# A change to a kernel

A Trainium2 kernel in raw Bass. Each change is traced through the code before it is run; then its result is given, and at the end why.

## The inputs

From the reference program:

~~~python
D_MODEL = 1024
BATCH = 1
SEQ = 1024
DEPTH = 1
N_META = 16
CHUNK = 128
Q_BLOCK = 128
PAD = CHUNK - N_META
D_SSD = 2 * D_MODEL
SSD_HEAD_DIM = 64
H_SSD = D_SSD // SSD_HEAD_DIM
SSD_GROUPS = 4
D_STATE = 128
CONV_K = 4
CONV_DIM = D_SSD + 2 * SSD_GROUPS * D_STATE
H_ATT = 16
ATT_HEAD_DIM = 64
D_ATT = H_ATT * ATT_HEAD_DIM
N_COLS = D_SSD + CONV_DIM + H_SSD + D_ATT + 3 * D_ATT + H_ATT + 2 * D_MODEL
EPS = 1e-6
PLE_DIM = 256
HEAD_DIM = 64
DIFF_HEADS = 4
DIFF_QK = 2 * HEAD_DIM
DIFF_V = 2 * HEAD_DIM
DIFF_WIDTH = DIFF_HEADS * DIFF_V
DIL_HEADS = 8
DIL_WIDTH = DIL_HEADS * HEAD_DIM
DIL_PATTERNS = ((128, 1), (512, 4), (2048, 16))
MIX_WIDTH = DIFF_WIDTH + DIL_WIDTH
NORM_EPS = 1e-6
MASK_VALUE = -1e30
IN_SPLIT_SIZES = (
    DIFF_HEADS * DIFF_QK,
    DIFF_HEADS * DIFF_QK,
    DIFF_WIDTH,
    DIL_WIDTH,
    DIL_WIDTH,
    DIL_WIDTH,
    MIX_WIDTH,
)
IN_WIDTH = sum(IN_SPLIT_SIZES)
_drawn_inputs = setup_inputs
def setup_inputs(seed=0):
    out = dict(first_inputs(seed))
    for name, value in second_inputs(seed + 1).items():
        if name != "x":
            out[name + "_2"] = value
    return out
def setup_inputs(seed=0):
    import zlib
    import numpy as np
    out = dict(_drawn_inputs(seed))
    spreads = {}
    factors = {'mix_norm_g_2': 6.635,
     'diff_q_norm_g_2': 8.0,
     'diff_k_norm_g_2': 8.0,
     'lambda_q1_2': 6.07,
     'lambda_k1_2': 4.399,
     'lambda_k2_2': 3.909,
     'diff_sub_norm_g_2': 8.0,
     'dil_q_norm_g_2': 8.0,
     'dil_k_norm_g_2': 8.0,
     'ple_norm_g_2': 8.0}
    for name, (base, spread) in spreads.items():
        noise = np.random.default_rng([zlib.crc32(name.encode()), seed]).standard_normal(out[name].shape)
        drawn = base * np.exp(spread * noise) if base else spread * noise
        out[name] = __import__('jax').numpy.asarray(drawn.astype(out[name].dtype))
    for name, factor in factors.items():
        out[name] = (out[name] * factor).astype(out[name].dtype)
    return out
~~~

## The kernel

This version passes the check below. Parts that the changes do not touch are left out, as marked.

~~~python
import concourse.bass as bass
from concourse import mybir
from contextlib import ExitStack
import math
F32 = mybir.dt.float32
F32R = mybir.dt.float32r
BF16 = mybir.dt.bfloat16
ALU = mybir.AluOpType
ACT = mybir.ActivationFunctionType
P = 128
D = 1024
T = 1024
META = 16
L = META + T
KT = D // P
CH = T // P
GROUPS, HG = 4, 8
# ... lines 18 to 21 left out
THIRDS = [(0, 348), (348, 696), (696, 1040)]
HALVES = [(META, META + 512), (META + 512, L)]
# ... lines 24 to 50 left out
def gemm_k(nc, out, w_hi, w_lo, a_hi, a_lo, k, kk=KT):
    nc.tensor.matmul(out, w_hi[:, k], a_hi, start=(k == 0), stop=False)
    nc.tensor.matmul(out, w_hi[:, k], a_lo, start=False, stop=False)
    return nc.tensor.matmul(out, w_lo[:, k], a_hi, start=False, stop=(k == kk - 1))
# ... lines 55 to 58 left out
        last = nc.tensor.matmul(out, w_lo[:, k], a_hi(k), start=False, stop=(k == kk - 1 and final))
# ... lines 60 to 63 left out
class Weights:
    def __init__(self, nc, ctx, name, raw_slots=4):
        self.nc, self.R = nc, raw_slots
        self.raw = ctx.enter_context(nc.sbuf_tensor(name + "_raw", [P, raw_slots, KT, P], F32))
        self.hi = ctx.enter_context(nc.sbuf_tensor(name + "_hi", [P, 2, KT, P], F32R))
        self.lo = ctx.enter_context(nc.sbuf_tensor(name + "_lo", [P, 2, KT, P], F32R))
# ... lines 70 to 96 left out
def norm_phase(nc, K, name, xT, cols, pieces, gain, u_hi, u_lo):
    C = cols
    with ExitStack() as ctx:
        sq = ctx.enter_context(nc.sbuf_tensor(name + "_sq", [P, 2, C], F32))
        rs = ctx.enter_context(nc.sbuf_tensor(name + "_rs", [P, C], F32))
# ... lines 102 to 104 left out
        squared, summed, rooted, inverted = s("_squared"), s("_summed"), s("_rooted"), s("_inverted")
        scaled, hi_ok, lo_ok = s("_scaled"), s("_hi"), s("_lo")
        block = ctx.enter_context(nc.Block())
        ps = K.psum
        @block.scalar
        def _(act):
# ... lines 111 to 115 left out
            for j, (a, b) in enumerate(pieces):
                nc.scalar.activation(rt[:, a:b], ps[:, 512 * j:512 * j + b - a], ACT.Sqrt, scale=1.0 / D,
                                     bias=K.eps[:, 0:1]).then_inc(rooted, 1)
# ... lines 119 to 145 left out
def load_phase(nc, K, xT):
    with ExitStack() as ctx:
# ... lines 148 to 151 left out
        turned, copied = s("x_turned"), s("x_copied")
        ms = s("eps_set")
        block = ctx.enter_context(nc.Block())
        ps = K.psum
# ... lines 156 to 191 left out
        def _(act):
            for c in range(CH + 1):
                a, b = chunk_cols(c)
                for h in range(2):
                    u = 2 * c + h
                    act.wait_ge(turned, u + 1)
                    bank = ps[:, 512 * (u % 4):512 * (u % 4) + 512].rearrange("p (f n) -> p f n", f=4)
                    nc.scalar.activation(xT[:, 4 * h:4 * h + 4, a:b], bank[:, :, 0:b - a], ACT.Copy).then_inc(copied, 1)
def small_phase(nc, K, u_hi, u_lo, sm):
    NCH = CH + 1
    with ExitStack() as ctx:
# ... lines 203 to 220 left out
        ps = K.psum
# ... lines 222 to 270 left out
        def _(dve):
# ... lines 272 to 284 left out
            tt, ts = nc.vector.tensor_tensor, nc.vector.tensor_scalar
# ... lines 286 to 317 left out
                nc.vector.tensor_copy(sm[:, g, 2], B["sp"][:, :, h])
                ch.link(tt(sm[:, g, 3], alast[:, :, h], acs[:, :, h], ALU.subtract))
            ch.link(nc.vector.memset(onesL[:, 0:1], 1.0))
def ssd_phase(nc, K, u_hi, u_lo, sm):
    NCH, NP = CH + 1, 6 * 3
    with ExitStack() as ctx:
        sb = lambda n, sh, dt=F32: ctx.enter_context(nc.sbuf_tensor(n, sh, dt))
        W = Weights(nc, ctx, "ws", 2)
# ... lines 326 to 336 left out
        par = sb("conv_par", [P, GROUPS, 38])
        s = lambda n: semaphore(nc, ctx, "s1_" + n)
        par_in, small_ok = s("par_in"), s("small_ok")
# ... lines 340 to 346 left out
        u_ok, sq_ok, norm_sum, rooted, yf_ok, stored = s("u"), s("sq"), s("normsum"), s("rooted"), s("yf"), s("stored")
        dchain = s("dve_chain")
        block = ctx.enter_context(nc.Block())
        ps = K.psum
        bank = lambda n, w=512: ps[:, 512 * n:512 * n + w]
# ... lines 352 to 471 left out
        def _(act):
            act.sem_inc(rooted, 2)
            with act.Fori(0, GROUPS) as g:
# ... lines 475 to 498 left out
                for h in range(2):
                    nc.scalar.activation(rms[:, 512 * h:512 * (h + 1)], bank(2 + h), ACT.Sqrt, scale=1.0 / 512,
                                         bias=K.eps[:, 0:1]).then_inc(rooted, 1)
# ... lines 502 to 505 left out
        def _(dve):
# ... lines 507 to 509 left out
            with dve.Fori(0, GROUPS) as g:
                ch = Chain(dve, dchain, 1 + 6 * 3 + 7 + 1, g)
                tt, stt = nc.vector.tensor_tensor, nc.vector.scalar_tensor_tensor
# ... lines 513 to 601 left out
        W = Weights(nc, ctx, "wo1", 4)
# ... lines 603 to 609 left out
        ps = K.psum
# ... lines 611 to 674 left out
def fox_phase(nc, K, u_hi, u_lo):
    PAIRS = ATT_H // 2
    NB = 16
# ... lines 678 to 680 left out
    NG = len(groups)
# ... lines 682 to 684 left out
    units = [(0, a, b) for a, b in HALVES] + [(1, a, b) for a, b in THIRDS] + [(2, a, b) for a, b in THIRDS] + \
            [(3, a, b) for a, b in HALVES]
    NU, USES, PER = len(units), len(units) + 3, len(units) + 5
    items = [(u, k) for u in range(NU) for k in range(KT)] + [(NU + m, 0) for m in range(3)]
    share = lambda x: items[len(items) * x // NG:len(items) * (x + 1) // NG]
    with ExitStack() as ctx:
        sb = lambda n, sh, dt=F32: ctx.enter_context(nc.sbuf_tensor(n, sh, dt))
        W = Weights(nc, ctx, "wf", 2)
        qT, kT, vT, zT = sb("f_qT", [P, 2, T]), sb("f_kT", [P, 2, L]), sb("f_vT", [P, L]), sb("f_zT", [P, 2, T])
        vtok = sb("f_v", [P, 2, CH + 1, P])
        ncb = sb("f_decay", [P, 2, 2, L])
        S = sb("f_scores", [P, 3, L])
        pt = sb("f_pT", [P, 2, 4, P])
        otok = sb("f_o", [P, CH, P])
        yt = sb("f_y", [P, T])
        mx, nm, ls, rl = (sb(n, [P, 2, NB]) for n in ("f_max", "f_negmax", "f_sum", "f_rsum"))
        s = lambda n: semaphore(nc, ctx, "f_" + n)
        nc_in = [s("decay_in0"), s("decay_in1")]
        mm6, free6, carried = s("bank6_full"), s("bank6_free"), s("carried")
        qk_ok, ttr_ok, neg_ok, exp_ok = s("qk"), s("biased"), s("negmax"), s("exp")
        turned, copy_dve, copy_act, pv_ok = s("turned"), s("copy_dve"), s("copy_act"), s("pv")
        rl_ok, o_ok, z_ok, stored = s("rl"), s("o"), s("z"), s("stored")
        block = ctx.enter_context(nc.Block())
        ps = K.psum
        sbase = lambda i: 0 if i % 2 else 1536
        TB, FB, OB = 2560, 3072, 3584
# ... lines 711 to 817 left out
        def _(act):
            act.sem_inc(free6, 1)
            def empty6(p, r, u):
                act.wait_ge(mm6, p * PER + u + 1)
                if u < NU:
# ... lines 823 to 825 left out
                    dst = [qT[:, r, a - META:b - META], kT[:, r, a:b], vT[:, a:b], zT[:, r, a - META:b - META]][t]
# ... lines 827 to 867 left out
        def _(dve):
# ... lines 869 to 872 left out
            def biased(p, r, b):
                j, i = step[b]
                n = keys(i)
                if b == 0:
                    dve.wait_ge(nc_in[r], p * 16 + 32 - 16 * r)
                dve.wait_ge(qk_ok, p * NB + b + 1)
                dve.wait_ge(turned, p * NG + last_of[b - 3] + 1 - (NG if b < 3 else 0) + NG)
                dve.sem_inc(carried, 1)
                nc.vector.tensor_tensor_reduce(out=S[:, b % 3, 0:n], in0=ps[:, sbase(i):sbase(i) + n], in1=ncb[:, r, j, 0:n],
                                               scale=0.125, scalar=-3e38, op0=ALU.add, op1=ALU.max,
                                               accum_out=mx[:, r, b:b + 1]).then_inc(ttr_ok, 1)
                dve.wait_ge(ttr_ok, p * NB + 2 * NB + b + 1)
                nc.vector.tensor_scalar(nm[:, r, b:b + 1], mx[:, r, b:b + 1], -1.0, None, ALU.mult).then_inc(neg_ok, 1)
            def one(p, r, more):
# ... lines 887 to 903 left out
                for hf in range(2):
                    dve.wait_ge(mm6, p * PER + PER + (USES if more else 0) + hf + 1)
                    nc.vector.tensor_tensor(yt[:, 512 * hf:512 * (hf + 1)], ps[:, FB:FB + 512],
                                            zT[:, r, 512 * hf:512 * (hf + 1)], ALU.mult).then_inc(free6, 1)
            def output(p, r, b):
                j, i = step[b]
                dve.wait_ge(exp_ok, p * NB + b + 1)
                nc.vector.reciprocal(rl[:, r, b:b + 1], ls[:, r, b:b + 1]).then_inc(rl_ok, 1)
                dve.wait_ge(rl_ok, p * NB + b + 1)
                dve.wait_ge(pv_ok, p * NG + last_of[b] + 1)
                nc.vector.tensor_scalar(otok[:, i, 64 * j:64 * j + 64], ps[:, OB:OB + 64], rl[:, r, b:b + 1], None,
                                        ALU.mult).then_inc(o_ok, 1)
# ... lines 916 to 918 left out
def merge_phase(nc, K, u_hi, u_lo):
    with ExitStack() as ctx:
        sb = lambda n, sh, dt=F32: ctx.enter_context(nc.sbuf_tensor(n, sh, dt))
        W = Weights(nc, ctx, "wm", 3)
# ... lines 923 to 926 left out
        bias = sb("m_bias", [P, 2 * KT])
# ... lines 928 to 932 left out
        ps = K.psum
# ... lines 934 to 941 left out
        def _(sp):
            W.credits_raw(sp)
            sp.dma_start(bias[:, :], K.d["gate_bias"]).then_inc(b_in, 16)
# ... lines 945 to 953 left out
        def _(pe):
            W.credits_used(pe)
            with pe.Fori(0, 4) as g:
                for q in range(2):
                    for n in range(3):
# ... lines 959 to 965 left out
                        wl, wh = W.lo[:, (3 * q + n) % 2], W.hi[:, (3 * q + n) % 2]
                        for h in range(2):
                            if n < 2:
                                act_hi = lambda k: u_hi[:, k, META + 512 * h:META + 512 * (h + 1)]
                                act_lo = lambda k: u_lo[:, k, META + 512 * h:META + 512 * (h + 1)]
# ... lines 971 to 975 left out
                        pe.sem_inc(W.used, 1)
        @block.scalar
        def _(act):
            act.sem_inc(sig_ok, 4)
# ... lines 980 to 982 left out
            for k in range(KT):
                act.wait_ge(y_in[k % 2], 16 * (k // 2 + 1))
                nc.scalar.activation(y_hi[:, k], raw[:, k % 2], ACT.Copy).then_inc(hi_ok, 1)
# ... lines 986 to 989 left out
            for f in range(KT):
                for n in range(2):
                    for h in range(2):
# ... lines 993 to 995 left out
                        nc.scalar.activation((sa if n else sg)[:, 512 * h:512 * (h + 1)], ps[:, 1024 * n + 512 * h:1024 * n + 512 * (h + 1)],
                                             ACT.Sigmoid, bias=bias[:, KT * n + f:KT * n + f + 1]).then_inc(sig_ok, 1)
# ... lines 998 to 1003 left out
        def _(dve):
            dve.sem_inc(g2_ok, 2)
# ... lines 1006 to 1008 left out
            for f in range(KT):
                dve.wait_ge(p_in[f % 2], 16 * (f // 2 + 1))
                p = pssd[:, f % 2]
                for h in range(2):
                    c = slice(512 * h, 512 * (h + 1))
                    dve.wait_ge(sig_ok, 4 + 4 * f + h + 1)
                    nc.vector.tensor_tensor(p[:, c], p[:, c], sg[:, c], ALU.mult).then_inc(g1_ok, 1)
                for h in range(2):
                    c = slice(512 * h, 512 * (h + 1))
# ... lines 1018 to 1022 left out
                    last = nc.vector.tensor_tensor(p[:, c], p[:, c], sa[:, c], ALU.add)
                    last.then_inc(g2_ok, 1)
                dve.wait_ge(g2_ok, 2 * f + 4)
                dve.sem_inc(m_ok, 1)
def linear_phase(nc, K, name, src, w_src, dst, raw_slots=4):
    with ExitStack() as ctx:
        sb = lambda n, sh, dt=F32: ctx.enter_context(nc.sbuf_tensor(name + n, sh, dt))
        W = Weights(nc, ctx, name + "w", raw_slots)
# ... lines 1031 to 1035 left out
        ps = K.psum
# ... lines 1037 to 1052 left out
        def _(pe):
            W.credits_used(pe)
            pe.wait_ge(lo_ok, KT)
            for f in range(KT):
                W.wait(pe, 0, 8, f)
                for h in range(2):
# ... lines 1059 to 1061 left out
                    gemm(nc, ps[:, 512 * (u % 8):512 * (u % 8 + 1)], W.hi[:, f % 2], W.lo[:, f % 2],
                         lambda k: a_hi[:, k, 512 * h:512 * (h + 1)], lambda k: a_lo[:, k, 512 * h:512 * (h + 1)]).then_inc(unit, 1)
                pe.wait_ge(unit, 2 * f + 2)
                pe.sem_inc(W.used, 1)
        @block.scalar
        def _(act):
            for k in range(KT):
                act.wait_ge(a_in[k % 4], 16 * (k // 4 + 1))
                nc.scalar.activation(a_hi[:, k], raw[:, k % 4], ACT.Copy).then_inc(hi_ok, 1)
            for u in range(2 * KT):
                act.wait_ge(unit, u + 1)
                nc.scalar.activation(dst[:, u // 2, 512 * (u % 2):512 * (u % 2 + 1)], ps[:, 512 * (u % 8):512 * (u % 8 + 1)],
                                     ACT.Copy).then_inc(copied, 1)
# ... lines 1075 to 1079 left out
def residual_phase(nc, K, o, gain, xr):
    with ExitStack() as ctx:
        sb = lambda n, sh, dt=F32: ctx.enter_context(nc.sbuf_tensor(n, sh, dt))
        sq, rs = sb("r_sq", [P, 2, T]), sb("r_rs", [P, T])
        s = lambda n: semaphore(nc, ctx, "r_" + n)
        x_in, squared, summed, rooted, inv, scaled, added = (s(n) for n in ["xin", "squared", "summed", "rooted", "inv", "scaled", "added"])
        block = ctx.enter_context(nc.Block())
        ps = K.psum
# ... lines 1088 to 1091 left out
        def _(act):
            for k in range(KT):
                if k >= 2:
                    act.wait_ge(summed, k - 1)
                nc.scalar.activation(sq[:, k % 2], o[:, k], ACT.Square).then_inc(squared, 1)
            act.wait_ge(summed, KT)
            for h in range(2):
                nc.scalar.activation(rs[:, 512 * h:512 * (h + 1)], ps[:, 512 * h:512 * (h + 1)], ACT.Sqrt, scale=1.0 / D,
                                     bias=K.eps[:, 0:1]).then_inc(rooted, 1)
        @block.tensor
        def _(pe):
            for k in range(KT):
                pe.wait_ge(squared, k + 1)
                for h in range(2):
                    last = nc.tensor.matmul(ps[:, 512 * h:512 * (h + 1)], K.ones[:, :], sq[:, k % 2, 512 * h:512 * (h + 1)],
                                            start=(k == 0), stop=(k == KT - 1))
                last.then_inc(summed, 1)
        @block.vector
        def _(dve):
            dve.wait_ge(rooted, 2)
            nc.vector.reciprocal(rs[:, :], rs[:, :]).then_inc(inv, 1)
            dve.wait_ge(inv, 1)
            for k in range(KT):
                nc.vector.scalar_tensor_tensor(o[:, k], o[:, k], gain[:, k:k + 1], rs[:, :], ALU.mult, ALU.mult).then_inc(scaled, 1)
            dve.wait_ge(x_in, 16)
            for k in range(KT):
                dve.wait_ge(scaled, k + 1)
                nc.vector.tensor_tensor(xr[:, k], xr[:, k], o[:, k], ALU.add).then_inc(added, 1)
def mixer_phase(nc, K, name, dil, u_hi, u_lo):
    NPASS, NB, NI = 4, 16, 8
    step = [(b // 8, b % 8) for b in range(NB)] if dil else [(b % 2, b // 2) for b in range(NB)]
    LEN = 2 * T - P
    NT = NB if dil else NI
    SPR = NB // NT
    NS = 3 if dil else 4
    VW = 64 if dil else P
    NG = 2 * NT
# ... lines 1129 to 1140 stand in the diff
    with ExitStack() as ctx:
        sb = lambda n, sh, dt=F32: ctx.enter_context(nc.sbuf_tensor(name + n, sh, dt))
        W = Weights(nc, ctx, name + "w", 2)
        qk = sb("_qk", [P, 2, 2, T])
        vT, zT = sb("_vT", [P, T]), sb("_zT", [P, 2, T])
        vtok = sb("_v", [P, 2, CH, P])
        dist = sb("_dist", [P, LEN])
        count = sb("_count", [P, LEN]) if dil else None
        bias = sb("_bias", [P, LEN])
        slopes, par = sb("_slopes", [P, 8]), sb("_par", [P, 3])
        S = sb("_scores", [P, NS, T])
        sq = sb("_sq", [P, 2, 512])
        pt = sb("_pT", [P, 2, 4, P])
        otok = sb("_o", [P, CH, P])
        osq = sb("_osq", [P, P])
# ... lines 1156 to 1173 stand in the diff
            else:
                eng.wait_ge(copy_dve, p * n_dve + x - sum(by_act[:x]) + 1)
        @block.sync
        def _(sp):
            W.credits_raw(sp)
            sp.dma_start(dist[:, :], K.d["dist"]).then_inc(par_in, 16)
            if dil:
                sp.dma_start(count[:, :], K.d["count"]).then_inc(par_in, 16)
# ... lines 1182 to 1188 stand in the diff
                    if n == 2 and p >= 2:
                        store(p - 2)
                    W.load(sp, p, 4, n, w_src[p, n])
            store(NPASS - 2)
            store(NPASS - 1)
            for r in range(2):
                sp.wait_ge(stored[r], 16 * NPASS // 2 + 16)
        @block.gpsimd
        def _(pool):
            with pool.Fori(0, NPASS) as h:
                for n in range(4):
                    W.split(pool, h, 4, n)
        @block.tensor
        def _(pe):
# ... lines 1203 to 1228 stand in the diff
                if b == 0:
                    pe.wait_ge(normed, p * 4 + 6)
                for f in range(2):
                    last = nc.tensor.matmul(ps[:, 1024 * (b % 2) + 512 * f:1024 * (b % 2) + 512 * (f + 1)],
                                            qk[64 * j:64 * j + 64, r, 0, P * i:P * (i + 1)],
                                            qk[64 * j:64 * j + 64, r, 1, 512 * f:512 * (f + 1)], start=True, stop=True)
                last.then_inc(qk_ok, 1)
            def turn(p, x):
                rd, g = x // 2, x % 2
                if g == 0:
                    pe.wait_ge(exp_ok if dil else w_ok, p * NT + rd + 1)
                if x >= 1:
                    wait_copy(pe, p, x - 1)
                for m in range(4):
                    last = nc.tensor.transpose(ps[:, TB + P * m:TB + P * (m + 1)],
                                               S[:, rd * SPR % NS, 512 * g + P * m:512 * g + P * (m + 1)], K.ident[:, :])
                last.then_inc(turned, 1)
            def values(p, r, x):
                rd, g = x // 2, x % 2
                j = step[rd][0] if dil else 0
                if g == 0:
                    pe.wait_ge(o_ok, p * NT + rd + 1)
                wait_copy(pe, p, x)
                for m in range(4):
                    last = nc.tensor.matmul(ps[:, OB:OB + VW], pt[:, x % 2, m], vtok[:, r, 4 * g + m, 64 * j:64 * j + VW],
                                            start=(g == 0 and m == 0), stop=(g == 1 and m == 3))
                last.then_inc(pv_ok, 1)
            def one(p, r, more):
                for x in range(NG):
                    turn(p, x)
                    if x % 2 == 0:
                        for b in range(x // 2 * SPR + 2, x // 2 * SPR + 2 + SPR):
                            if b < NB:
                                scores(p, r, b)
                    if more:
                        for item in share(x):
                            project(p + 1, 1 - r, item)
                    if x >= 1:
                        values(p, r, x - 1)
                values(p, r, NG - 1)
                if more:
                    scores(p + 1, 1 - r, 0)
                    scores(p + 1, 1 - r, 1)
                    for item in tail:
                        project(p + 1, 1 - r, item)
                if dil:
# ... lines 1275 to 1320 stand in the diff
                                     accum_out=ls[:, r, b:b + 1]).then_inc(exp_ok, 1)
# ... lines 1322 to 1328 stand in the diff
                        act.wait_ge(turned, p * NG + x + 1)
                        if x >= 2:
                            act.wait_ge(pv_ok, p * NG + x - 1)
                        nc.scalar.activation(pt[:, x % 2].rearrange("p m n -> p (m n)"), ps[:, TB:TB + 512], ACT.Copy).then_inc(copy_act, 1)
                    if x % 2 == 0:
                        for b in range(x // 2 * SPR + 2, x // 2 * SPR + 2 + SPR):
                            if b < NB:
# ... lines 1336 to 1341 stand in the diff
                if more:
                    exps(p + 1, 1 - r, 0)
# ... lines 1344 to 1361 stand in the diff
        @block.vector
        def _(dve):
            dve.sem_inc(ttr_ok, 2)
            dve.sem_inc(normed, 2)
            dve.sem_inc(o_ok, 1)
            for r in range(2):
                dve.sem_inc(stored[r], 16)
            dve.wait_ge(par_in, 16 * n_par)
            stt, tt = nc.vector.scalar_tensor_tensor, nc.vector.tensor_tensor
            def norm(p, r, item):
                u, k = item
# ... lines 1373 to 1390 stand in the diff
                    dve.wait_ge(turned, p * NG + 2 * rd + 2)
                dve.sem_inc(carried, 1)
                o = T - P - P * i
                nc.vector.tensor_tensor_reduce(out=S[:, b % NS], in0=ps[:, 1024 * (b % 2):1024 * (b % 2 + 1)],
                                               in1=bias[:, o:o + T], scale=0.125, scalar=-3e38,
# ... lines 1396 to 1401 stand in the diff
            def mix(p, r, rd):
                b = 2 * rd
                inverse(p, r, b)
                inverse(p, r, b + 1)
                dve.wait_ge(rl_ok, p * NB + b + 2)
                nc.vector.tensor_scalar(S[:, (b + 1) % 4], S[:, (b + 1) % 4], rl[:, r, b + 1:b + 2], K.neglam[:, 0:1],
                                        ALU.mult, ALU.mult).then_inc(part_ok, 1)
                dve.wait_ge(part_ok, p * NT + rd + 1)
                stt(S[:, b % 4], S[:, b % 4], rl[:, r, b:b + 1], S[:, (b + 1) % 4], ALU.mult, ALU.add).then_inc(w_ok, 1)
            def output(p, r, rd):
                if dil:
                    j, i = step[rd]
                    inverse(p, r, rd)
                    dve.wait_ge(rl_ok, p * NB + rd + 1)
                    dve.wait_ge(pv_ok, p * NG + 2 * rd + 2)
                    nc.vector.tensor_scalar(otok[:, i, 64 * j:64 * j + 64], ps[:, OB:OB + 64], rl[:, r, rd:rd + 1], None,
                                            ALU.mult).then_inc(o_ok, 1)
                else:
                    dve.wait_ge(pv_ok, p * NG + 2 * rd + 2)
                    dve.sem_inc(carried, 1)
                    nc.vector.tensor_copy(otok[:, rd], ps[:, OB:OB + P]).then_inc(o_ok, 1)
            def one(p, r, more):
                for x in range(NG):
                    rd = x // 2
                    if not by_act[x]:
                        dve.wait_ge(turned, p * NG + x + 1)
                        if x >= 2:
                            dve.wait_ge(pv_ok, p * NG + x - 1)
                        nc.vector.tensor_copy(pt[:, x % 2].rearrange("p m n -> p (m n)"), ps[:, TB:TB + 512]).then_inc(copy_dve, 1)
# ... lines 1431 to 1437 stand in the diff
                        mix(p, r, rd + 1)
                    if more and x >= 1:
                        for item in share(x - 1):
# ... lines 1441 to 1465 stand in the diff
def lambda_phase(nc, K):
    LAM0 = 0.8 - 0.6 * math.exp(0.0)
    with ExitStack() as ctx:
        sb = lambda n, sh: ctx.enter_context(nc.sbuf_tensor("lam_" + n, sh, F32))
        v, pr, e, par = sb("v", [P, 4, 64]), sb("pr", [P, 2, 64]), sb("e", [P, 2]), sb("par", [P, 3])
        s = lambda n: semaphore(nc, ctx, "lam_" + n)
        v_in, V, A = s("in"), s("dve"), s("act")
        block = ctx.enter_context(nc.Block())
        @block.sync
        def _(sp):
            sp.dma_start(v[:, :, :].rearrange("p a b -> p (a b)"), K.d["lambdas"].to_broadcast([P, 256])).then_inc(v_in, 16)
            sp.dma_start(par[:, :], K.d["par_diff"]).then_inc(v_in, 16)
        @block.scalar
        def _(act):
            act.wait_ge(V, 2)
            nc.scalar.activation(e[:, :], e[:, :], ACT.Exp).then_inc(A, 1)
        @block.vector
        def _(dve):
# ... lines 1484 to 1490 left out
            ch.link(nc.vector.tensor_scalar(K.neglam[:, :], K.neglam[:, :], -LAM0, None, ALU.add))
            ch.link(nc.vector.tensor_scalar(K.outgain[:, :], par[:, 2:3], 1.0 - LAM0, None, ALU.mult))
def add_phase(nc, K, xr, o):
    with ExitStack() as ctx:
        added = semaphore(nc, ctx, "added2")
        block = ctx.enter_context(nc.Block())
        @block.vector
        def _(dve):
            for k in range(KT):
                nc.vector.tensor_tensor(xr[:, k], xr[:, k], o[:, k], ALU.add).then_inc(added, 1)
def final_phase(nc, K, u_hi, u_lo, xr):
    with ExitStack() as ctx:
        sb = lambda n, sh, dt=F32: ctx.enter_context(nc.sbuf_tensor("g_" + n, sh, dt))
        W = Weights(nc, ctx, "gw", 4)
# ... lines 1505 to 1512 left out
        gate_mm, ple_mm, sig_ok, prod_ok, sum_ok, turned, copied = (s(n) for n in
            ["gate_mm", "ple_mm", "sig", "prod", "sum", "turned", "copied"])
        stored = [s("stored0"), s("stored1")]
        block = ctx.enter_context(nc.Block())
        ps = K.psum
        out = K.d["out"][0].rearrange("(c p) (f n) -> f p c n", p=P, n=P)
        def back(act, f):
            for h in range(2):
                act.wait_ge(turned, 2 * f + h + 1)
                if f >= 2:
                    act.wait_ge(stored[f % 2], 16 * (f // 2))
                nc.scalar.activation(ot[:, f % 2, 4 * h:4 * h + 4].rearrange("p c n -> p (c n)"),
                                     ps[:, 2048 + 512 * h:2048 + 512 * (h + 1)], ACT.Copy).then_inc(copied, 1)
# ... lines 1526 to 1550 left out
        def _(pe):
            W.credits_used(pe)
            pe.wait_ge(in_p, 16)
            for c in range(CH):
                if c == 4:
                    pe.wait_ge(p_ok, 2)
                for k in range(2):
                    last = nc.tensor.transpose(ps[:, 3072 + 512 * k + P * (c % 4):3072 + 512 * k + P * (c % 4 + 1)],
                                               p_in[:, c, P * k:P * (k + 1)], K.ident[:, :])
                last.then_inc(pturn, 1)
            def turn(f):
                pe.wait_ge(sum_ok, f + 1)
                for h in range(2):
                    if f >= 1:
                        pe.wait_ge(copied, 2 * f + h - 1)
                    for m in range(4):
                        last = nc.tensor.transpose(ps[:, 2048 + 512 * h + P * m:2048 + 512 * h + P * (m + 1)],
                                                   xr[:, f, 512 * h + P * m:512 * h + P * (m + 1)], K.ident[:, :])
                    last.then_inc(turned, 1)
            for f in range(KT):
                W.wait(pe, 0, 8, f)
                for h in range(2):
                    c = slice(512 * h, 512 * (h + 1))
                    if f >= 1:
                        pe.wait_ge(sig_ok, 2 * (f - 1) + h + 1)
                    gemm(nc, ps[:, c], W.hi[:, f % 2], W.lo[:, f % 2], lambda k: u_hi[:, k, c], lambda k: u_lo[:, k, c]).then_inc(gate_mm, 1)
                pe.wait_ge(gate_mm, 2 * f + 2)
                pe.sem_inc(W.used, 1)
# ... lines 1579 to 1581 left out
                for h in range(2):
                    c = slice(512 * h, 512 * (h + 1))
# ... lines 1584 to 1591 left out
        def _(act):
            for g in range(2):
                act.wait_ge(pturn, 4 * g + 4)
                for k in range(2):
                    nc.scalar.activation(pT[:, k, 512 * g:512 * (g + 1)], ps[:, 3072 + 512 * k:3072 + 512 * (k + 1)], ACT.Copy).then_inc(p_ok, 1)
            act.wait_ge(p_ok, 4)
            nc.scalar.activation(p_hi[:, :, :], pT[:, :, :], ACT.Copy).then_inc(p_hi_ok, 1)
# ... lines 1599 to 1608 left out
        def _(dve):
            dve.wait_ge(p_hi_ok, 1)
            nc.vector.tensor_tensor(p_lo[:, :, :], pT[:, :, :], p_hi[:, :, :].bitcast(F32), ALU.subtract).then_inc(p_lo_ok, 1)
            for f in range(KT):
# ... lines 1613 to 1616 left out
                nc.vector.tensor_tensor(xr[:, f], xr[:, f], gate[:, :], ALU.add).then_inc(sum_ok, 1)
def program(nc, d, s):
    K = Kernel(d, s)
    with ExitStack() as top:
        sb = lambda n, sh, dt=F32: top.enter_context(nc.sbuf_tensor(n, sh, dt))
        K.psum = top.enter_context(nc.psum_tensor("psum", [P, 4096], F32))
        K.ident, K.tri, K.ones = sb("ident", [P, P]), sb("tri", [P, P]), sb("ones", [P, P])
        K.identb, K.maskb = sb("identb", [P, P], BF16), sb("maskb", [P, P], BF16)
        K.eps = sb("eps", [P, 1])
        K.mask = sb("mask", [P, P])
        K.pairs = sb("pairs", [P, P])
        K.neglam, K.outgain = sb("neglam", [P, 1]), sb("outgain", [P, 1])
        K.gains = sb("gains", [P, 4 * KT])
        with ExitStack() as one:
            sb1 = lambda n, sh, dt=F32: one.enter_context(nc.sbuf_tensor(n, sh, dt))
            u_hi, u_lo = sb1("u_hi", [P, KT, L], F32R), sb1("u_lo", [P, KT, L], F32R)
# ... lines 1633 to 1685 left out
def kernel(**inputs):
# ... lines 1687 to 1690 left out
    I = {k: np.asarray(v) for k, v in inputs.items()}
# ... lines 1692 to 1728 left out
    dist = np.abs(np.arange(P)[:, None] + (T - P) - np.arange(2 * T - P)[None, :])
# ... lines 1730 to 1752 left out
~~~

## The check

Each version is built for the chip and then run in the instruction-level simulator with its race detector on. The run must end, and the outputs must be finite and agree with the reference within bounds. A version can fail by a data race, a semaphore race, a deadlock, NaN or inf, wrong values, a read of memory that it has not written, or a refusal by the build. The simulator fills memory that was never written with NaN and refuses most reads of bytes that still belong to an earlier tile.

## Change 1, to the kernel above

~~~diff
--- before.py
+++ after.py
@@ -1129,12 +1129,11 @@
     by_act = [x % 2 == 1 or not dil for x in range(NG)]
     n_act, n_dve = sum(by_act), NG - sum(by_act)
     units = [(t, 512 * h, 512 * (h + 1)) for t in range(4) for h in range(2)]
-    NU, USES, PER = len(units), len(units) + 2, len(units) + 4
-    SUMS = 10
-    items = []
-    for u in range(NU):
-        items += [(u, k) for k in range(4)] + ([(SUMS + u - 1, 0)] if 1 <= u <= 4 else []) + [(u, k) for k in range(4, KT)]
-    items += [(NU, 0), (NU + 1, 0)]
+    NU, SUMS = len(units), 10
+    order = [0, 1, SUMS, 2, SUMS + 1, 3, SUMS + 2, 4, SUMS + 3, 5, 6, 7, NU, NU + 1]
+    USES, PER = len(order), len(order) + 2
+    use_of = {u: n for n, u in enumerate(order)}
+    items = [(u, k) for u in order for k in range(KT if u < NU else 1)]
     TAIL = 9
     body, tail = items[:-TAIL], items[-TAIL:]
     share = lambda x: body[len(body) * x // NG:len(body) * (x + 1) // NG]
@@ -1156,18 +1155,20 @@
         mx, nm, ls, rl = (sb(n, [P, 2, NB]) for n in ("_max", "_negmax", "_sum", "_rsum"))
         oss = sb("_oss", [P, NI])
         s = lambda n: semaphore(nc, ctx, name + "_" + n)
-        par_in, mm6, free6, squared, summed, logged, rooted, normed = (s(n) for n in
-            ["par", "bank6_full", "bank6_free", "squared", "summed", "logged", "rooted", "normed"])
+        par_in, full, free, squared, inv, normed = (s(n) for n in
+            ["par", "bank56_full", "bank56_free", "squared", "inv", "normed"])
         bias_ok, qk_ok, ttr_ok, neg_ok, exp_ok, carried = (s(n) for n in ["bias", "qk", "biased", "negmax", "exp", "carried"])
-        turned, copy_act, copy_dve, pv_ok, rl_ok, part_ok, w_ok, o_ok, ss_ok, on_ok, z_ok = (s(n) for n in
-            ["turned", "copy_act", "copy_dve", "pv", "rl", "part", "w", "o", "ss", "on", "z"])
+        turned, copy_act, copy_dve, pv_ok, rl_ok, part_ok, w_ok, o_ok, ss_ok, or_ok, on_ok, z_ok = (s(n) for n in
+            ["turned", "copy_act", "copy_dve", "pv", "rl", "part", "w", "o", "ss", "or", "on", "z"])
         stored = [s("stored0"), s("stored1")]
         block = ctx.enter_context(nc.Block())
         ps = K.psum
-        TB, SB, FB, OB = 2048, 2560, 3072, 3584
+        TB, OB = 2048, 3584
+        shared = lambda n: ps[:, 2560 + 512 * (n % 2):3072 + 512 * (n % 2)]
         w_src = (K.d["w_dil"] if dil else K.d["w_diff"]).rearrange("(g n) p k -> g n p k", g=NPASS)
         tile0 = 4 if dil else 0
         n_par = 4 if dil else 3
+        before_y = lambda p, more: p * PER + PER + (USES if more else 0)
         def wait_copy(eng, p, x):
             if by_act[x]:
                 eng.wait_ge(copy_act, p * n_act + sum(by_act[:x]) + 1)
@@ -1182,7 +1183,7 @@
             sp.dma_start(slopes[:, :], K.d["slopes_dil"] if dil else K.d["slopes_diff"]).then_inc(par_in, 16)
             sp.dma_start(par[:, :], K.d["par_dil"] if dil else K.d["par_diff"]).then_inc(par_in, 16)
             def store(p):
-                sp.wait_ge(free6, p * PER + PER + (USES if p + 1 < NPASS else 0) + 3)
+                sp.wait_ge(free, before_y(p, p + 1 < NPASS) + 4)
                 sp.dma_start(K.s["mix"][tile0 + p], zT[:, p % 2]).then_inc(stored[p % 2], 16)
             for p in range(NPASS):
                 for n in range(4):
@@ -1203,26 +1204,25 @@
             W.credits_used(pe)
             def project(p, r, item):
                 u, k = item
+                n = use_of[u]
+                out = shared(n)
+                if k == 0:
+                    pe.wait_ge(free, p * PER + max(n + 1, 2))
                 if u >= SUMS:
-                    n = u - SUMS
-                    pe.wait_ge(logged, p * 4 + n + 1)
-                    pe.wait_ge(squared, p * 4 + n + 1)
-                    nc.tensor.matmul(ps[:, SB:SB + 512], K.pairs[:, :], sq[:, n % 2], start=True, stop=True).then_inc(summed, 1)
-                    return
-                if k == 0:
-                    pe.wait_ge(free6, p * PER + u + 1)
-                if u < NU:
+                    pe.wait_ge(squared, p * 4 + u - SUMS + 1)
+                    nc.tensor.matmul(out, K.pairs[:, :], sq[:, u % 2], start=True, stop=True).then_inc(full, 1)
+                elif u < NU:
                     t, a, b = units[u]
                     if k == 0 and u % 2 == 0:
                         W.wait(pe, p, 4, t)
-                    last = gemm_k(nc, ps[:, FB:FB + b - a], W.hi[:, t % 2], W.lo[:, t % 2], u_hi[:, k, a:b], u_lo[:, k, a:b], k)
+                    last = gemm_k(nc, out, W.hi[:, t % 2], W.lo[:, t % 2], u_hi[:, k, a:b], u_lo[:, k, a:b], k)
                     if k == KT - 1:
-                        last.then_inc(mm6, 1)
+                        last.then_inc(full, 1)
                 else:
                     for m in range(4):
                         c = 4 * (u - NU) + m
-                        last = nc.tensor.transpose(ps[:, FB + P * m:FB + P * (m + 1)], vT[:, P * c:P * (c + 1)], K.ident[:, :])
-                    last.then_inc(mm6, 1)
+                        last = nc.tensor.transpose(out[:, P * m:P * (m + 1)], vT[:, P * c:P * (c + 1)], K.ident[:, :])
+                    last.then_inc(full, 1)
             def scores(p, r, b):
                 j, i = step[b]
                 pe.wait_ge(ttr_ok, p * NB + b + 1)
@@ -1275,46 +1275,43 @@
                     pe.wait_ge(o_ok, p * NT + NT + 1)
                 else:
                     pe.wait_ge(on_ok, p + 1)
+                pe.wait_ge(free, before_y(p, more) + 2)
                 for hf in range(2):
-                    pe.wait_ge(free6, p * PER + PER + (USES if more else 0) + hf + 1)
                     for m in range(4):
-                        last = nc.tensor.transpose(ps[:, FB + P * m:FB + P * (m + 1)], otok[:, 4 * hf + m], K.ident[:, :])
-                    last.then_inc(mm6, 1)
+                        last = nc.tensor.transpose(shared(hf)[:, P * m:P * (m + 1)], otok[:, 4 * hf + m], K.ident[:, :])
+                    last.then_inc(full, 1)
             for item in items:
                 project(0, 0, item)
             scores(0, 0, 0)
             scores(0, 0, 1)
-            pe.wait_ge(free6, USES + 1)
-            pe.sem_inc(mm6, 2)
+            pe.wait_ge(free, USES + 2)
+            pe.sem_inc(full, 2)
             run_passes(pe, NPASS, one)
         @block.scalar
         def _(act):
-            act.sem_inc(free6, 1)
-            act.sem_inc(logged, 1)
+            act.sem_inc(free, 2)
             def serve(p, r, item):
                 u, k = item
+                if k < KT - 1 and u < NU:
+                    return
+                bank = shared(use_of[u])
+                act.wait_ge(full, p * PER + use_of[u] + 1)
                 if u >= SUMS:
-                    n = u - SUMS
-                    act.wait_ge(summed, p * 4 + n + 1)
-                    nc.scalar.activation(sq[:, n % 2], ps[:, SB:SB + 512], ACT.Ln, scale=1.0 / 64, bias=K.eps[:, 0:1]).then_inc(logged, 1)
-                    act.wait_ge(logged, p * 4 + n + 2)
-                    nc.scalar.activation(sq[:, n % 2], sq[:, n % 2], ACT.Exp, scale=-0.5).then_inc(rooted, 1)
+                    nc.scalar.activation(sq[:, u % 2], bank, ACT.Sqrt, scale=1.0 / 64, bias=K.eps[:, 0:1]).then_inc(free, 1)
                 elif u >= NU:
-                    act.wait_ge(mm6, p * PER + u + 1)
                     c = 4 * (u - NU)
-                    nc.scalar.activation(vtok[:, r, c:c + 4].rearrange("p c n -> p (c n)"), ps[:, FB:FB + 512], ACT.Copy).then_inc(free6, 1)
-                elif k == KT - 1:
-                    act.wait_ge(mm6, p * PER + u + 1)
+                    nc.scalar.activation(vtok[:, r, c:c + 4].rearrange("p c n -> p (c n)"), bank, ACT.Copy).then_inc(free, 1)
+                else:
                     t, a, b = units[u]
                     if u % 2 == 1:
                         act.sem_inc(W.used, 1)
                     if u < 4:
                         act.wait_ge(normed, p * 4 + u - 2 + 1 + 2)
-                        nc.scalar.activation(sq[:, u % 2], ps[:, FB:FB + 512], ACT.Square).then_inc(squared, 1)
+                        nc.scalar.activation(sq[:, u % 2], bank, ACT.Square).then_inc(squared, 1)
                     if u == 6:
                         act.wait_ge(stored[r], p * 8 - 8 * r + 16)
                     dst = [qk[:, r, 0, a:b], qk[:, r, 1, a:b], vT[:, a:b], zT[:, r, a:b]][t]
-                    nc.scalar.activation(dst, ps[:, FB:FB + 512], ACT.Copy).then_inc(free6, 1)
+                    nc.scalar.activation(dst, bank, ACT.Copy).then_inc(free, 1)
             def exps(p, r, b):
                 act.wait_ge(neg_ok, p * NB + b + 1)
                 nc.scalar.activation(S[:, b % NS], S[:, b % NS], ACT.Exp, bias=nm[:, r, b:b + 1],
@@ -1322,7 +1319,7 @@
             def output_squares(p, rd):
                 act.wait_ge(o_ok, p * NT + rd + 2)
                 nc.scalar.activation(osq[:, :], otok[:, rd], ACT.Square, accum_out=oss[:, rd:rd + 1]).then_inc(ss_ok, 1)
-                act.wait_ge(ss_ok, p * (NT + 2) + rd + 1)
+                act.wait_ge(ss_ok, p * (NT + 1) + rd + 1)
             def one(p, r, more):
                 for x in range(NG):
                     if by_act[x]:
@@ -1336,6 +1333,9 @@
                                 exps(p, r, b)
                     elif not dil and x >= 3:
                         output_squares(p, x // 2 - 1)
+                    if x == NG // 2:
+                        act.wait_ge(free, p * PER + USES + 2)
+                        nc.scalar.activation(zT[:, r], zT[:, r], ACT.Silu).then_inc(z_ok, 1)
                     if more:
                         for item in share(x):
                             serve(p + 1, 1 - r, item)
@@ -1344,18 +1344,14 @@
                     exps(p + 1, 1 - r, 1)
                 if not dil:
                     output_squares(p, NT - 1)
-                    nc.scalar.activation(oss[:, :], oss[:, :], ACT.Ln, scale=1.0 / P, bias=K.eps[:, 0:1]).then_inc(ss_ok, 1)
-                    act.wait_ge(ss_ok, p * (NT + 2) + NT + 1)
-                    nc.scalar.activation(oss[:, :], oss[:, :], ACT.Exp, scale=-0.5).then_inc(ss_ok, 1)
+                    nc.scalar.activation(oss[:, :], oss[:, :], ACT.Sqrt, scale=1.0 / P, bias=K.eps[:, 0:1]).then_inc(ss_ok, 1)
                 if more:
                     for item in tail:
                         serve(p + 1, 1 - r, item)
-                act.wait_ge(free6, p * PER + PER + (USES if more else 0) + 1)
-                nc.scalar.activation(zT[:, r], zT[:, r], ACT.Silu).then_inc(z_ok, 1)
             for item in items:
                 serve(0, 0, item)
-            act.wait_ge(free6, USES + 1)
-            act.sem_inc(free6, 2)
+            act.wait_ge(free, USES + 2)
+            act.sem_inc(free, 2)
             exps(0, 0, 0)
             exps(0, 0, 1)
             run_passes(act, NPASS, one)
@@ -1373,18 +1369,24 @@
                 if u >= SUMS:
                     n = u - SUMS
                     t, a, b = units[n]
-                    dve.wait_ge(rooted, p * 4 + n + 1)
+                    dve.wait_ge(free, p * PER + use_of[u] + 3)
+                    nc.vector.reciprocal(sq[:, n % 2], sq[:, n % 2]).then_inc(inv, 1)
+                    dve.wait_ge(inv, p * 4 + n + 1)
                     stt(qk[:, r, t, a:b], qk[:, r, t, a:b], par[:, t:t + 1], sq[:, n % 2], ALU.mult, ALU.mult).then_inc(normed, 1)
-            def biased(p, r, b):
+            def piece(run, n, m=1):
+                c, at = slice(LEN - P * (n + m), LEN - P * n), slopes[:, bass.ds(run, 1)]
+                if dil:
+                    stt(bias[:, c], dist[:, c], at, count[:, c], ALU.mult, ALU.add).then_inc(bias_ok, 1)
+                else:
+                    nc.vector.tensor_scalar(bias[:, c], dist[:, c], at, None, ALU.mult).then_inc(bias_ok, 1)
+            def biased(p, r, b, more):
                 j, i = step[b]
-                if b == 0 or (dil and b == 8):
-                    at = slopes[:, bass.ds(p * 2 + j if dil else p, 1)]
-                    dve.wait_ge(ttr_ok, p * NB + b + 2)
-                    if dil:
-                        stt(bias[:, :], dist[:, :], at, count[:, :], ALU.mult, ALU.add).then_inc(bias_ok, 1)
-                    else:
-                        nc.vector.tensor_scalar(bias[:, :], dist[:, :], at, None, ALU.mult).then_inc(bias_ok, 1)
-                    dve.wait_ge(bias_ok, p * 2 + j + 1 if dil else p + 1)
+                run = p * 2 + j if dil else p
+                first, last = (True, True) if dil else (j == 0, j == 1)
+                ahead = more or (dil and j == 0)
+                if first:
+                    piece(run, 7 + i)
+                    dve.wait_ge(bias_ok, run * 15 + 8 + (2 * i if ahead else i))
                 dve.wait_ge(qk_ok, p * NB + b + 1)
                 if b >= NS:
                     rd = (b - NS) // SPR
@@ -1396,6 +1398,8 @@
                                                op0=ALU.add, op1=ALU.max, accum_out=mx[:, r, b:b + 1]).then_inc(ttr_ok, 1)
                 dve.wait_ge(ttr_ok, p * NB + b + 3)
                 nc.vector.tensor_scalar(nm[:, r, b:b + 1], mx[:, r, b:b + 1], -1.0, None, ALU.mult).then_inc(neg_ok, 1)
+                if last and ahead and i < 7:
+                    piece(run + 1, i)
             def inverse(p, r, b):
                 dve.wait_ge(exp_ok, p * NB + b + 1)
                 nc.vector.reciprocal(rl[:, r, b:b + 1], ls[:, r, b:b + 1]).then_inc(rl_ok, 1)
@@ -1431,7 +1435,7 @@
                     if x % 2 == 0:
                         for b in range(rd * SPR + 2, rd * SPR + 2 + SPR):
                             if b < NB:
-                                biased(p, r, b)
+                                biased(p, r, b, more)
                         if rd >= 1:
                             output(p, r, rd - 1)
                     elif not dil and rd + 1 < NT:
@@ -1441,25 +1445,29 @@
                             norm(p + 1, 1 - r, item)
                 output(p, r, NT - 1)
                 if more:
-                    biased(p + 1, 1 - r, 0)
-                    biased(p + 1, 1 - r, 1)
+                    biased(p + 1, 1 - r, 0, True)
+                    biased(p + 1, 1 - r, 1, True)
                     if not dil:
                         mix(p + 1, 1 - r, 0)
                 if not dil:
-                    dve.wait_ge(ss_ok, p * (NT + 2) + NT + 2)
+                    dve.wait_ge(ss_ok, p * (NT + 1) + NT + 1)
+                    nc.vector.reciprocal(oss[:, :], oss[:, :]).then_inc(or_ok, 1)
+                    dve.wait_ge(or_ok, p + 1)
                     tt(otok[:, :, :], otok[:, :, :], oss[:, :].unsqueeze(2).to_broadcast([P, NI, P]), ALU.mult).then_inc(on_ok, 1)
                 dve.wait_ge(z_ok, p + 1)
                 for hf in range(2):
                     c = slice(512 * hf, 512 * (hf + 1))
-                    dve.wait_ge(mm6, p * PER + PER + (USES if more else 0) + hf + 1)
+                    dve.wait_ge(full, before_y(p, more) + hf + 1)
                     if dil:
-                        tt(zT[:, r, c], ps[:, FB:FB + 512], zT[:, r, c], ALU.mult).then_inc(free6, 1)
+                        tt(zT[:, r, c], shared(hf), zT[:, r, c], ALU.mult).then_inc(free, 1)
                     else:
-                        stt(zT[:, r, c], ps[:, FB:FB + 512], K.outgain[:, 0:1], zT[:, r, c], ALU.mult, ALU.mult).then_inc(free6, 1)
+                        stt(zT[:, r, c], shared(hf), K.outgain[:, 0:1], zT[:, r, c], ALU.mult, ALU.mult).then_inc(free, 1)
             for item in items:
                 norm(0, 0, item)
-            biased(0, 0, 0)
-            biased(0, 0, 1)
+            piece(0, 0, 7)
+            dve.sem_inc(bias_ok, 6)
+            biased(0, 0, 0, True)
+            biased(0, 0, 1, True)
             if not dil:
                 mix(0, 0, 0)
             run_passes(dve, NPASS, one)
~~~

### Trace

1. The diff, hunk by hunk.
- `order`, `use_of`, `items`: 14 bank uses per pass, `USES` 14, `PER` 16. Each `SUMS` item becomes a bank use.
- Semaphores: `full`/`free` replace `mm6`/`free6`; `summed`, `logged` and `rooted` go; `inv` and `or_ok` come. `shared(n)` alternates PSUM columns 2560 and 3072 (banks 5 and 6).
- `store`: waits `free` at `before_y + 4`.
- `project`: output to `shared(n)`, wait on `free`.
- Output transposes: both halves in the two banks after one wait.
- `serve`: Ln/Exp become `ACT.Sqrt`, releasing the bank.
- `output_squares`: `ss_ok` period becomes NT+1.
- `Silu` on `zT` moves to `x == NG // 2`.
- `oss`: one Sqrt on the Scalar engine, reciprocal on the Vector engine.
- `norm`: reciprocal of `sq`, waiting on `inv`.
- `piece`/`biased`: `bias` is built in 128-column pieces, some ahead for the next run; counter `bias_ok`.
- Callers pass `more`, or literal `True`; a prologue builds seven pieces.

2. Do the bank uses count right? Positions: 0→0, 1→1, 10→2, 2→3, 11→4, 3→5, 12→6, 4→7, 13→8, 5→9, 6→10, 7→11, 8→12, 9→13. `free` starts at 2 through `act.sem_inc(free, 2)`. Use n waits `p * PER + max(n + 1, 2)`, so uses 0 to n-2 are released, and n-2 is the last on that bank. First trips: n=0 waits 2, n=1 waits 2, n=2 waits 3. After the prologue the value is 16, then `act.sem_inc(free, 2)` gives 18, which pass 1's use 0 waits for (16+2). Closed.

3. Do the output uses fit that count? For p=0, `before_y` is 0+16+14=30, and the Tensor engine waits 32 = 2+16+14, so every projection use is evacuated. The two Vector multiplies make 34: `store(0)` waits 34 and pass 2's use 0 waits 34. For p=3 without more, `before_y` is 64; the pass 2 outputs are uses 62 and 63, so 64 and 65 follow. USES is even, so the parity of banks 5 and 6 holds. Closed by `pe.wait_ge(free, before_y(p, more) + 2)`.

4. Can the new item order deadlock? Indices: unit 0 ends at 7, unit 1 at 15, S0 is 16, unit 2 is 17–24, S1 is 25, unit 3 ends at 33. `body` holds 61 items. With NG=16 the shares start at 0,3,7,11,15,19,22,26,30. Unit 2's Square on the Scalar engine falls in share 6 and needs S0's norm; S0 is in share 4, which the Vector engine treats at x=5. Unit 3 in share 8 needs S1 from share 6, treated at x=7. With NG=32, S0 is in share 8 (norm at x=9) and unit 2 ends in share 13. Unit 2's first matmul, item 17, needs unit 1's evacuation at item 15, which depends on no later item. No cycle appears in these lines.

5. Is `sq` safe? Sqrt overwrites `sq[:, u % 2]` only after `full` of the sum matmul that read it. The Vector reciprocal waits `p * PER + use_of[u] + 3`, meaning uses 0 to n released, including this Sqrt and the earlier Copy into `qk`. The multiply then waits on `inv`. The next Square into that slot waits on `normed`. Closed.

6. `Silu` at mid-pass waits `free >= p*16+16`, that is 2 plus all 14 uses of pass p, so `zT[:, r]` is written. The multiply still waits `z_ok`. `ss_ok` gives 8 squares plus one Sqrt, 9 per pass; the reciprocal waits p*9+9 and the multiply waits `or_ok`. Closed.

7. Bias geometry: LEN = 1920 = 15 pieces. Block i reads columns 896-128i to 1920-128i, that is pieces i to i+7. Block i therefore needs one new piece, 7+i, and piece i is dead after the block's last read, which `dve.wait_ge(ttr_ok, p * NB + b + 3)` completes. Writing piece i of the next run there is sound.

8. Does `bias_ok` count agree? Prologue: 1 + 6 = 7. A run adds 8 own pieces and 7 ahead, 15. Ahead run, block i: run*15 + 7 + (i+1) + i = run*15 + 8 + 2i, as written. Run without ahead: run*15 + 8 + i, as written, provided no ahead piece is issued in that run at all.

9. Is that proviso kept? The dilated mixer has blocks 0 and 1 both with j=0, where `ahead = more or (dil and j == 0)` is true anyway; its last run has j=1 and gets the real `more`. No conflict. In the other mixer step is `(b % 2, b // 2)`, so block 1 is j=1, i=0 with `last` true. Pass 2 (`more` true) calls `biased(p + 1, 1 - r, 1, True)` with p+1=3. Then `ahead` is true and `piece(run + 1, i)` issues piece(4, 0), though pass 3 is the final one. Column 4 of `slopes` ([P, 8]) exists and piece 0 is never read again, so its data are harmless. Its increment is not.

10. Numbers for pass 3: on entry run*15+7 = 52. Block 0: piece(3, 7) makes 53, and the wait is 53. Block 1: piece(4, 0) makes 54. Block 2 (j=0, i=1) comes with `more` false: it issues piece(3, 8), then waits 45+8+1 = 54, already reachable from piece(4, 0). The true completion of piece(3, 8) is 55. Block 4 (i=2) waits 55 while its own piece makes 56; all later blocks are one short as well.

11. Does another wait order the piece before the reduce? Between them stand `dve.wait_ge(qk_ok, ...)`, raised by score matmuls that do not depend on `bias`; for b >= NS a wait on `turned`, also independent of this piece; and `dve.sem_inc(carried, 1)`, which waits for nothing. The reduce reads `bias[:, o:o + T]` at o=768, columns 768–1791; piece(3, 8) writes 768–895. The Trainium skill, on the Vector engine, says that the pipeline drain does not make a same-engine read after write safe without a semaphore. The body of `run_passes` is left out, but a last pass with `more` false follows from `store`'s `p + 1 < NPASS`, and the printed calls hand `True` to the block that precedes it.

12. Weighing: bank rotation, norms and gating close. The riskiest access does not: in the last pass of the mixer without `dil`, the extra increment lets the bias wait pass before the fresh piece lands. The write and the read of `bias` are then unordered on every schedule. Values might still come out right in timing, but the race detector should report it first. The forecast is a data race.

Verdict before the run: it fails with a data race (chance of passing: 5 in 100).

### Result

The version failed with a data race.

~~~text
RaceCondition: Single-core race (core 0)
READ(md_bias) without proper synchronization with prior op WRITE(md_bias) which is DVE instruction #2108, but this READ is only synchronized with DVE instructions through #2105.
Prior Instruction I-13913 : DVE TensorScalarPtr out=[dt.float32@md_bias_set+768:[[1920, 128], [1, 128]]] in=[dt.float32@md_dist_set+768:[[1920, 128], [1, 128]], dt.float32@md_slopes_set+3:[[8, 128], [1, 1]]] op0=AluOpType.mult reverse0=False op1=AluOpType.bypass reverse1=False apply_transpose=False is_tensor_scalar_addr=False is_scalar_tensor_tensor=False is_tensor_tensor_scan=False negate_second_output=False  update:S[md_bias]++1
Current Instruction I-13917 : DVE TENSOR_TENSOR_REDUCE_ADD_MAX out=[dt.float32@md_scores_set+2048:[[4096, 128], [1, 1024]], dt.float32@md_max_set+18:[[32, 128], [1, 1]]] in=[dt.float32@psum_set:[[4096, 128], [1, 1024]], dt.float32@md_bias_set+768:[[1920, 128], [1, 1024]], -300000000000000000000000000000000000000, 0.125] isa_opcode=174 verify=True op_name=TENSOR_TENSOR_REDUCE_ADD_MAX rd1_en=True subdim=0 shape=CustomDveShape.TTSS imm2=0.0 row=1 perf_max=0 stateful=False 
~~~

## Trying a fix

Steps 9 and 10 found this fault. The message's write, DVE #2108, is piece(3, 8) at `md_bias` offset 768 with slope column 3. Its read is block 2's reduce over 1024 columns from 768, synchronized only through #2105. The repair has to issue piece 0 of the next run only where a next run exists.

~~~diff
--- before.py
+++ after.py
@@ -1399,5 +1399,5 @@
                 dve.wait_ge(ttr_ok, p * NB + b + 3)
                 nc.vector.tensor_scalar(nm[:, r, b:b + 1], mx[:, r, b:b + 1], -1.0, None, ALU.mult).then_inc(neg_ok, 1)
-                if last and ahead and i < 7:
+                if last and ahead and i < 7 and (dil or i > 0):
                     piece(run + 1, i)
             def inverse(p, r, b):
@@ -1426,4 +1426,6 @@
                     nc.vector.tensor_copy(otok[:, rd], ps[:, OB:OB + P]).then_inc(o_ok, 1)
             def one(p, r, more):
+                if more and not dil:
+                    piece(p + 1, 0)
                 for x in range(NG):
                     rd = x // 2
~~~

Block 1 has already waited for its reduce when `one` starts, so piece 0 is dead there. With `more`, block 2 counts 7+1+1+1 = 10, which is 8+2i. In pass 3 it counts 7+1+1 = 9, which is 8+i, and later blocks follow. The dilated mixer keeps its order and counts. The early failure may have hidden a fault in the dilated mixer or the outputs, and the left-out `run_passes` is a smaller risk, so a pass is likely but not certain. Chance of passing: 82 in 100.

The patched version passed the check.

The pass confirms the new counts, with 10 against 8+2i before the last pass and 9 against 8+i in it; the patched version was not run on a chip. It cures the fault: the stray `piece(4, 0)` is gone and no wait was added. In the mixer without `dil`, piece 0 of the next run is now issued at the start of `one`, no longer right after block 1. The dilated mixer needs no mend, since its blocks 0 and 1 have j=0.

## Why change 1 failed

The rule comes from the message and from the Trainium skill on the Vector engine: there a same-engine read after write needs a wait or an explicit drain. A count serves as that wait only if its target can be met only once the very write that is read is done. Before the change one instruction built the whole of `bias` per run, and the wait for `bias_ok` at `p + 1` (`p * 2 + j + 1` with `dil`) could be met only once that write was done, whatever `more` was. On a chip the outcome is unclear: the skill measured stale tails read at once, whereas this reduce reaches column 895 only after 127 elements (not run).

The trace in hindsight. The forecast was right, and steps 9 and 10 decided it. One phrase in step 11 is false: score matmuls "that do not depend on `bias`". For block 2, `scores` waits `ttr_ok` at 3·16+2+1 = 51, which needs block 0's reduce of pass 3, a reader of `bias`. That reduce precedes `piece(3, 8)`, so the conclusion stands. That the final pass runs with `more` false rests on the left-out `run_passes`; the message bears it out. The patched version passed with the lines of steps 2 to 6 untouched, so the bank rotation and gating closed there hold in the simulator.

To carry over. When a semaphore target uses one of two formulas chosen by a flag, check that every call belonging to one run, including calls issued ahead from the previous pass, adds the increments which that formula counts; one extra increment lets later waits pass before their own write.
